# One transformer block: attention beside a recurrent branch, then a gated MLP

A Trainium2 kernel in Tile, and a series of changes to it. Each change is traced through the code, then its result is given.

The kernel normalises 2048 rows of width 1024, transposes them on TensorE into `F32R` high and low parts, and forms each projection as three products accumulated in PSUM. A recurrent branch (`lru`) and an attention branch with 8 query heads and 2 key heads follow, joined by an output projection, a second norm and a gated MLP. The stages are Python generators that `weave`, `run_all` and `advance` step in fixed proportions, so the code's order interleaves TensorE, ScalarE, VectorE, GpSimd and DMA work. Intermediate results such as `q_d`, `k_d` and `v_d` pass through DRAM. The framework places all semaphores from the recorded reads and writes, while pools with a fixed number of slots per tag limit how far the stages run ahead.

## The inputs

The reference program's inputs, by name, type and shape:

~~~text
x: float32 [1, 2048, 1024]
norm1_g: float32 [1, 1024]
w_in: float32 [1, 1024, 1792]
q_norm_g: float32 [1, 64]
k_norm_g: float32 [1, 64]
lru_conv_w: float32 [1, 4, 512]
lru_conv_b: float32 [1, 512]
wa_f: float32 [1, 8, 64, 64]
ba_f: float32 [1, 8, 64]
wx_f: float32 [1, 8, 64, 64]
bx_f: float32 [1, 8, 64]
lam_f: float32 [1, 512]
wa_b: float32 [1, 8, 64, 64]
ba_b: float32 [1, 8, 64]
wx_b: float32 [1, 8, 64, 64]
bx_b: float32 [1, 8, 64]
lam_b: float32 [1, 512]
w_out: float32 [1, 1024, 1024]
norm2_g: float32 [1, 1024]
w_up: float32 [1, 1024, 6144]
up_conv_w: float32 [1, 3, 6144]
up_conv_b: float32 [1, 6144]
w_down: float32 [1, 3072, 1024]
final_g: float32 [1024]
~~~

## The kernel

This version passes the check below. Parts that the changes do not touch are left out, as marked.

~~~python
import math
from contextlib import ExitStack
import numpy as np
import concourse.bass as bass
import concourse.tile as tile
from concourse import mybir
from concourse._compat import with_exitstack
F32 = mybir.dt.float32
F32R = mybir.dt.float32r
BF16 = mybir.dt.bfloat16
I32 = mybir.dt.int32
AF = mybir.ActivationFunctionType
ALU = mybir.AluOpType
AX = mybir.AxisListType
PSUM = bass.MemoryType.PSUM
DRAM = bass.MemoryType.DRAM
S = 2048
D = 1024
KT = 8
NB = 4
H = 8
KV = 2
HD = 64
CT = 4
FT = 24
EPS = 1e-6
HALO = 1026
NU = NB * H
def f32(ap):
    return ap.bitcast(F32)
def raw_bits(ap):
    return f32(ap) if ap.dtype == F32R else ap
def advance(g, n):
    for _ in range(n):
        next(g, None)
def tail_part(g, n):
    for _ in range(n):
        next(g, None)
        yield
def chain(*gens):
    for g in gens:
        yield from g
def run_all(*streams):
    live = [[g, 0, n] for g, n in streams if g is not None]
    while live:
        live.sort(key=lambda s: (s[1] + 1) / s[2])
        s = live[0]
        try:
            next(s[0])
            s[1] += 1
        except StopIteration:
            live.remove(s)
def weave(main, n, *sides):
    done = [0] * len(sides)
    for i in range(n):
        next(main, None)
        for j, (g, c, a, z) in enumerate(sides):
            due = min(c, max(0, -(-c * (i + 1 - a) // (z - a))))
            advance(g, due - done[j])
            done[j] = max(due, done[j])
    for _ in main:
        pass
@with_exitstack
def block_kernel(ctx, tc, x, g1, wqkv, wxy, qkg, rope, cw, cb, wg, bg, lam, w_out, g2,
                 w_up, ucw, ucb, w_down, gf, ident, out):
    nc = tc.nc
    ACT, DVE, POOL, PE, SP = nc.scalar, nc.vector, nc.gpsimd, nc.tensor, nc.sync
    def dma(out, in_, eng=SP):
        eng.dma_start(out=raw_bits(out), in_=raw_bits(in_))
    const = ctx.enter_context(tc.tile_pool(name="const", bufs=1))
    dram = ctx.enter_context(tc.tile_pool(name="dram", bufs=1, space=DRAM))
    def load_const(name, shape, src):
        t = const.tile(shape, F32, name=name)
        dma(out=t, in_=src)
        return t
    q_d = [dram.tile([2, H * HD, 512], F32R, name=f"q_d{c}") for c in range(NB)]
    k_d = [dram.tile([2, 128, 512], F32R, name=f"k_d{c}") for c in range(NB)]
    v_d = [dram.tile([128, 4, KV, 128], F32R, name=f"v_d{c}") for c in range(NB)]
    lru_d = [dram.tile([128, 4, S], F32, name=f"lru_d{ct}") for ct in range(CT)]
    o_d = [dram.tile([4, 128, 512], F32, name=f"o_d{c}") for c in range(NB)]
    sig_d = dram.tile([NB * 4, 2, 512], F32, name="sig_d")
    rin_d = dram.tile([NB * 4, 2, 512], F32, name="rin_d")
    last_d = dram.tile([2, 192, 512], F32, name="last_d")
    mx_d = [dram.tile([1, 512], F32R, name=f"mx_d{i}") for i in range(2)]
    x1_d = [dram.tile([4, 128, D], F32, name=f"x1_d{c}") for c in range(NB)]
    h2_d = [dram.tile([128, 2, D], F32R, name=f"h2_d{k}") for k in range(KT)]
    def rsqrt(pool, ss, n, scale, tag):
        v = pool.tile([128, n], F32, tag=f"{tag}v", name=f"{tag}v")
        y = pool.tile([128, n], F32, tag=f"{tag}y", name=f"{tag}y")
        t = pool.tile([128, n], F32, tag=f"{tag}t", name=f"{tag}t")
        DVE.tensor_scalar(v, ss, scale, EPS, ALU.mult, ALU.add)
        DVE.tensor_scalar(t.bitcast(I32), v.bitcast(I32), 1, None, ALU.arith_shift_right)
        DVE.tensor_scalar(y.bitcast(I32), t.bitcast(I32), -1, 0x5F3759DF, ALU.mult, ALU.add)
        for _ in range(3):
            DVE.tensor_tensor(out=t, in0=y, in1=y, op=ALU.mult)
            DVE.scalar_tensor_tensor(out=t, in0=t, scalar=-0.5, in1=v, op0=ALU.mult, op1=ALU.mult)
            DVE.scalar_tensor_tensor(out=y, in0=t, scalar=1.5, in1=y, op0=ALU.add, op1=ALU.mult)
        return y
    def split(hi, lo, src, e_hi, e_lo):
        if e_hi is ACT:
            ACT.activation(out=hi, in_=src, func=AF.Copy)
        elif e_hi is POOL:
            POOL.tensor_scalar(hi, src, 1.0, 1.0, ALU.mult, ALU.mult)
        else:
            DVE.tensor_copy(hi, src)
        e_lo.tensor_tensor(out=lo, in0=src, in1=f32(hi), op=ALU.subtract)
    def transposed_split(ps_pool, src, g, dst, e_hi):
        for k in range(KT):
            tp = ps_pool.tile([128, 512], F32, tag="tp", name="tp")
# ... lines 110 to 120 left out
    with tc.manual_schedule():
# ... lines 122 to 124 left out
        rstd1 = const.tile([128, 16], F32, name="rstd1")
        edge = const.tile([128, 2 * KT], F32R, name="edge")
        def opener(stack, side="left"):
            def pool(name, bufs, **kw):
                return stack.enter_context(tc.tile_pool(name=name, bufs=bufs, side=side, **kw))
            return pool
# ... lines 131 to 147 left out
        def load_x(b):
            xt[b] = []
            for r in range(4):
                t = xp.tile([128, D], F32, tag="x", name="x_t")
                dma(out=t, in_=x[(b * 4 + r) * 128:(b * 4 + r + 1) * 128, :])
                xt[b].append(t)
        def prep(b, first, eng):
            for r0 in (0, 2):
                if first:
                    ss = t2p.tile([128, 2], F32, tag="ss", name="ss")
                    for r in (r0, r0 + 1):
                        junk = t2p.tile([128, D], BF16, tag="gy", name="junk")
                        ACT.activation(out=junk, in_=xt[b][r], func=AF.Square, accum_out=ss[:, r - r0:r - r0 + 1])
                        yield
                    y = rsqrt(t2p, ss, 2, 1.0 / D, "r2")
                    DVE.tensor_copy(rstd1[:, b * 4 + r0:b * 4 + r0 + 2], y)
                for r in (r0, r0 + 1):
                    y = rstd1[:, b * 4 + r:b * 4 + r + 1]
                    if eng is ACT:
                        ACT.activation(out=xt[b][r], in_=xt[b][r], func=AF.Copy, scale=y)
                    else:
                        eng.tensor_scalar(xt[b][r], xt[b][r], y, 1.0, ALU.mult, ALU.mult)
                    yield
        def trans(b, after, e_hi):
            hT[b] = []
            def dst(k):
                p = hpx[-1] if b % 2 == 0 and k < (2 if len(hpx) < 2 else 1) else hp
                hi = p.tile([128, 512], F32R, tag="hi", name="h_hi")
                lo = p.tile([128, 512], F32R, tag="lo", name="h_lo")
                hT[b].append((hi, lo))
                return hi, lo, None
            yield from transposed_split(ps_t, xt.pop(b), g1_s, dst, e_hi)
            if after is not None:
                load_x(after)
        def products(n, mm, done, tg=None, ahead=2):
            if tg is None:
                for i in range(n):
                    for k in range(KT):
                        mm(i, k)
                        if k % 2 and k < KT - 1:
                            yield
                    done(i)
                    yield
                return
            if ahead == 2:
                advance(tg, 2)
            for i, k in ((0, 0), (1, 0), (2, 0), (0, 1), (1, 1), (2, 1), (3, 0), (3, 1)):
                mm(i, k)
                if i % 2:
                    yield
                if i + k == 3:
                    next(tg, None)
            next(tg, None)
            for k in range(2, KT - 2):
                for i in range(n):
                    mm(i, k)
                    if i % 2:
                        if i == n - 1:
                            next(tg, None)
                        yield
            for _ in tg:
                pass
            for i in range(n):
                mm(i, KT - 2)
                mm(i, KT - 1)
                done(i)
                yield
        wg_s = lw.tile([128, 4, CT, 128], F32, name="wg_s")
        bg_s = lw.tile([128, 4, CT], F32, name="bg_s")
        cw_s = lw.tile([128, CT, 4], F32, name="cw_s")
        cb_s = lw.tile([128, CT], F32, name="cb_s")
        lam_s = lw.tile([128, 2 * CT], F32, name="lam_s")
        w8 = lw.tile([128, 2 * CT], F32, name="w8")
        w8n = lw.tile([128, 2 * CT], F32, name="w8n")
        st = lw.tile([128, CT], F32, name="st")
        def decay():
            a1 = t1.tile([128, 2 * CT], F32, name="la")
            y = t1.tile([128, 2 * CT], F32, name="ly")
            z = t1.tile([128, 2 * CT], F32, name="lz")
            q = t1.tile([128, 2 * CT], F32, name="lq")
# ... lines 228 to 244 left out
        def lru(s, e, b):
# ... lines 246 to 248 left out
            for c0 in range(0, CT, 2):
                rt, it, us = {}, {}, {}
                both = [(ct, dr) for ct in (c0, c0 + 1) for dr in range(2)]
                def conv(ct):
                    xc = xcs[ct] = t1.tile([128, 512], F32, tag=f"xc{ct}", name="xc")
                    src = lambda j: xr[b, ct][:, o + j - 2:o + j - 2 + n]
                    POOL.tensor_scalar(xc[:, 0:n], src(0), cw_s[:, ct, 0:1], cb_s[:, ct:ct + 1], ALU.mult, ALU.add)
                    for j in range(1, 4):
                        DVE.scalar_tensor_tensor(out=xc[:, 0:n], in0=src(j), scalar=cw_s[:, ct, j:j + 1],
                                                 in1=xc[:, 0:n], op0=ALU.mult, op1=ALU.add)
                def gate(ct, g):
                    ps = ps_g.tile([128, 512], F32, tag="pg", name="pg")
                    PE.matmul(ps[:, 0:n], lhsT=wg_s[:, g, ct, :], rhs=xcs[ct][:, 0:n], start=True, stop=True)
                    d = t1.tile([128, 512], F32, tag=f"g{g}{ct % 2}", name="gate")
                    ACT.activation(out=d[:, 0:n], in_=ps[:, 0:n], func=AF.Sigmoid, bias=bg_s[:, g, ct:ct + 1])
                    return d
                def decays(ct, dr):
                    r = rt[ct, dr] = gate(ct, 2 * dr)
                    w = dr * CT + ct
                    u = us[ct, dr] = t1.tile([128, 512], F32, tag=f"u{dr}{ct % 2}", name="u")
                    ACT.activation(out=u[:, 0:n], in_=r[:, 0:n], func=AF.Tanh, scale=w8[:, w:w + 1])
                def inputs(ct, dr):
                    d = it[ct, dr] = gate(ct, 2 * dr + 1)
                    POOL.tensor_tensor(out=d[:, 0:n], in0=d[:, 0:n], in1=xcs[ct][:, 0:n], op=ALU.mult)
                def powers(ct, dr):
                    r, u, w = rt[ct, dr], us[ct, dr], dr * CT + ct
                    ACT.activation(out=r[:, 0:n], in_=r[:, 0:n], func=AF.Exp, scale=w8n[:, w:w + 1])
                    sq = t2p.tile([128, 512], F32, tag="sq", name="sq")
                    DVE.tensor_tensor(out=sq[:, 0:n], in0=r[:, 0:n], in1=r[:, 0:n], op=ALU.mult)
                    DVE.scalar_tensor_tensor(out=u[:, 0:n], in0=sq[:, 0:n], scalar=1.0, in1=u[:, 0:n],
                                             op0=ALU.add, op1=ALU.mult)
                def store(ct, dr):
# ... lines 281 to 286 left out
                    if dr == 0:
                        hf = t2p.tile([128, 512], F32, tag="hf", name="hf")
# ... lines 289 to 322 left out
        def lru_of(b):
            for s, e in pieces[b]:
                yield from lru(s, e, b)
# ... lines 326 to 331 left out
        def load_w(ct, e_hi=POOL, e_lo=POOL):
            raw = rawp.tile([128, KT, 128], F32, tag="raw", name="raw")
            dma(out=raw, in_=wxy[ct])
            wp = wxp if ct < CT else wyp
            hi = wp.tile([128, KT, 128], F32R, name=f"wx_hi{ct}")
            lo = wp.tile([128, KT, 128], F32R, name=f"wx_lo{ct}")
            split(hi, lo, raw, e_hi, e_lo)
            wx[ct] = hi, lo
        def project(b, ct0):
            ps = {}
            def mm(i, k):
                if i not in ps:
                    ps[i] = ps_m.tile([128, 512], F32, tag="pm", name="pm")
                w_hi, w_lo = wx[ct0 + i]
                hi, lo = hT[b][k]
                for n, (lh, rh) in enumerate(((w_hi, hi), (w_hi, lo), (w_lo, hi))):
                    PE.matmul(ps[i], lhsT=lh[:, k, :], rhs=rh, start=k == 0 and n == 0, stop=k == KT - 1 and n == 2)
            return ps, mm
        def emit_xr(b, tg, ahead=2):
            ps, mm = project(b, 0)
            def done(ct):
                t = xrp.tile([128, 517], F32, tag="xr", name="xr")
# ... lines 354 to 362 left out
        def emit_yr(b):
            ps, mm = project(b, CT)
            gy = {}
            def gelu(ct, src):
                ACT.activation(out=gy[ct], in_=src, func=AF.Gelu_apprx_tanh)
                dma(out=lru_d[ct][:, 3, b * 512:(b + 1) * 512], in_=gy[ct])
            def done(ct):
                if b < NB - 1:
                    gy[ct] = gyp.tile([128, 512], F32, tag="gy", name="gy")
# ... lines 372 to 375 left out
                elif ct % 2:
                    for c in (ct - 1, ct):
                        gy[c] = t2p.tile([128, 512], F32, tag="gy", name="gy")
# ... lines 379 to 396 left out
        def load_raw():
            cut = next(more, None)
            if cut:
                w = cut[1].stop - cut[1].start
                raws.append(rawp.tile([128, 1024 // w, w], F32, tag="raw", name="raw"))
                dma(out=raws[-1], in_=wqkv[:, cut[0], cut[1]])
        for b in range(NB - 1):
# ... lines 404 to 409 left out
            weave(emit_xr(b + 1, tg, 3), 16, (side, 18, 0, 16))
        phx.close()
        wqp = opener(phx)("a_wq", 1)
        wq_hi = wqp.tile([128, KT, 512], F32R, name="wq_hi")
        wq_lo = wqp.tile([128, KT, 512], F32R, name="wq_lo")
        def split_wq():
            for k in range(0, KT, 2):
                split(wq_hi[:, k:k + 2, :], wq_lo[:, k:k + 2, :], raws.pop(0), ACT, DVE)
                load_raw()
                yield
        tail = lru_of(NB - 1)
        weave(emit_yr(NB - 1), 16, (tail, 34, 0, 16), (prep(2, False, POOL), 4, 4, 16), (split_wq(), 4, 1, 13))
        phy.close()
        phk = ExitStack()
        with ExitStack() as ph:
            pool = opener(ph)
            wp = pool("a_w", 1)
            s1 = pool("a_s1", 1)
            sp_ = pool("a_s", 2)
            zps = [pool("a_z", 4)]
            phz, phh = ExitStack(), ExitStack()
            qkg_s = wp.tile([128, 2, HD], F32, name="qkg_s")
            dma(out=qkg_s, in_=qkg)
            wk_hi = wp.tile([128, KT, 256], F32R, name="wk_hi")
            wk_lo = wp.tile([128, KT, 256], F32R, name="wk_lo")
            def split_wk():
                for k in range(0, KT, 4):
                    split(wk_hi[:, k:k + 4, :], wk_lo[:, k:k + 4, :], raws.pop(0), ACT, DVE)
                    yield
                DVE.tensor_scalar(qkg_s[:, 0, :], qkg_s[:, 0, :], HD ** -0.5, None, ALU.mult)
            angles = {}
            def load_angles(b):
                angles[b] = s1.tile([128, 2, 4, HD], F32, tag="cs", name="cs")
                dma(out=angles[b], in_=rope[:, :, b * 4:b * 4 + 4, :])
            def tables(b):
                cs = angles.pop(b)
                tab = s1.tile([128, 2, 2, 4, HD], F32, tag="tab", name="tab")
                for i in range(2):
                    gcos = qkg_s[:, i:i + 1, :].to_broadcast([128, 4, HD])
                    POOL.tensor_tensor(out=tab[:, i, 0], in0=cs[:, 0], in1=gcos, op=ALU.mult)
                    for o in range(2):
                        gs = qkg_s[:, i:i + 1, 32 * (1 - o):32 * (1 - o) + 32].to_broadcast([128, 4, 32])
                        POOL.tensor_tensor(out=tab[:, i, 1, :, 32 * o:32 * o + 32],
                                           in0=cs[:, 1, :, 32 * o:32 * o + 32], in1=gs, op=ALU.mult)
                return tab
            zq_t, zk_t = {}, {}
            def kv_proj(b, tg=None):
                zk_t[b] = s1.tile([128, 4, 128], F32, tag="zk", name="zk_s")
                ssk = sp_.tile([128, 8], F32, tag="ssk", name="ssk")
                vhl = s1.tile([128, 4, KV, 128], F32R, tag="vhl", name="vhl")
                ps = {}
                def mm(r, k):
                    if r not in ps:
                        ps[r] = (ps_k if ps_k and r < 2 else ps_m).tile([128, 512], F32, tag="pm", name="zk")[:, 0:256]
                    hi, lo = hT[b][k]
                    for n, (lh, rh) in enumerate(((hi, wk_hi), (hi, wk_lo), (lo, wk_hi))):
                        PE.matmul(ps[r], lhsT=lh[:, r * 128:(r + 1) * 128], rhs=rh[:, k, :],
                                  start=k == 0 and n == 0, stop=k == KT - 1 and n == 2)
                def done(r):
                    sq = sp_.tile([128, 512], F32, tag="sq", name="sq")
                    ACT.activation(out=sq[:, 0:128], in_=ps[r][:, 0:128], func=AF.Square)
                    ACT.activation(out=zk_t[b][:, r, :], in_=ps[r][:, 0:128], func=AF.Copy)
                    vps = ps[r][:, 128:256].rearrange("p (g d) -> p g d", d=HD)
                    ACT.activation(out=vhl[:, r, :, 64:128], in_=vps, func=AF.Copy)
                    DVE.tensor_reduce(out=ssk[:, r * 2:r * 2 + 2],
                                      in_=sq[:, 0:128].rearrange("p (h d) -> p h d", d=HD), axis=AX.X, op=ALU.add)
                    DVE.tensor_tensor(out=vhl[:, r, :, 0:64], in0=vps, in1=f32(vhl[:, r, :, 64:128]), op=ALU.subtract)
                    if r == 3:
                        dma(out=v_d[b], in_=vhl)
                        zk_t[b, "y"] = rsqrt(sp_, ssk, 8, 1.0 / HD, "r8")
                yield from products(4, mm, done, tg)
            def to_dram(zs, d, pp=None, tp=None):
                if tp is None:
                    tp = ps_t.tile([128, 512], F32, tag="tp", name="tz")
                for r in range(4):
                    PE.transpose(tp[:, r * 128:(r + 1) * 128], zs[r], idn)
                t = (pp or sp_).tile([128, 2, 512], F32R, tag="plo" if pp else "t", name="t")
                split(t[:, 0], t[:, 1], tp, ACT, DVE)
                dma(out=d.rearrange("e p q -> p e q"), in_=t)
            def k_rope(b, tab):
                z = zk_t[b].rearrange("p r (h d) -> p (r h) d", d=HD)
                DVE.tensor_tensor(out=z, in0=z, in1=zk_t[b, "y"].rearrange("p (h o) -> p h o", o=1).to_broadcast([128, 8, HD]),
                                  op=ALU.mult)
                t2 = sp_.tile([128, 4, KV, HD], F32, tag="sq", name="t2")
                z4 = zk_t[b].rearrange("p r (h d) -> p r h d", d=HD)
                for o in range(2):
                    sin = tab[:, 1, 1, :, 32 * o:32 * o + 32].rearrange("p r (u d) -> p r u d", u=1)
                    DVE.tensor_tensor(out=t2[:, :, :, 32 * o:32 * o + 32], in0=z4[:, :, :, 32 * (1 - o):32 * (1 - o) + 32],
                                      in1=sin.to_broadcast([128, 4, KV, 32]), op=ALU.mult)
                cos = tab[:, 1, 0].rearrange("p r (u d) -> p r u d", u=1)
                DVE.tensor_tensor(out=z4, in0=z4, in1=cos.to_broadcast([128, 4, KV, HD]), op=ALU.mult)
                DVE.tensor_tensor(out=z4, in0=z4, in1=t2, op=ALU.add)
                yield
            def k_out(b):
                to_dram([zk_t[b][:, r, :] for r in range(4)], k_d[b])
                yield
            def q_proj(b, tg=None):
                ssq = sp_.tile([128, 32], F32, tag="ssq", name="ssq")
                zq_t[b] = []
                ps = {}
                def mm(r, k):
                    if r not in ps:
                        ps[r] = ps_m.tile([128, 512], F32, tag="pm", name="zq")
                    hi, lo = hT[b][k]
                    for n, (lh, rh) in enumerate(((hi, wq_hi), (hi, wq_lo), (lo, wq_hi))):
                        PE.matmul(ps[r], lhsT=lh[:, r * 128:(r + 1) * 128], rhs=rh[:, k, :],
                                  start=k == 0 and n == 0, stop=k == KT - 1 and n == 2)
                def done(r):
                    sq = sp_.tile([128, 512], F32, tag="sq", name="sq")
                    ACT.activation(out=sq, in_=ps[r], func=AF.Square)
                    z = zps[1 - b % 2].tile([128, 512], F32, tag="zq", name="zq_s")
                    ACT.activation(out=z, in_=ps[r], func=AF.Copy)
                    DVE.tensor_reduce(out=ssq[:, r * 8:r * 8 + 8], in_=sq.rearrange("p (h d) -> p h d", d=HD),
                                      axis=AX.X, op=ALU.add)
                    zq_t[b].append(z)
                    if r % 2:
                        zq_t[b, r // 2] = rsqrt(sp_, ssq[:, r * 8 - 8:r * 8 + 8], 16, 1.0 / HD, "r16")
                yield from products(4, mm, done, tg)
            def q_post(b, tab):
                for r0 in (0, 2):
                    y = zq_t[b, r0 // 2].rearrange("p (r h o) -> p r h o", r=2, o=1)
                    zs = [zq_t[b][r].rearrange("p (h d) -> p h d", d=HD) for r in (r0, r0 + 1)]
                    t2 = [sp_.tile([128, 8, HD], F32, tag="sq", name="t2") for _ in range(2)]
                    for i, z in enumerate(zs):
                        DVE.tensor_tensor(out=z, in0=z, in1=y[:, i].to_broadcast([128, 8, HD]), op=ALU.mult)
                    for i, e in ((0, POOL), (1, DVE)):
                        sin = tab[:, 0, 1, r0 + i, :].rearrange("p (u o d) -> p u o d", u=1, o=2)
                        e.tensor_tensor(out=t2[i].rearrange("p h (o d) -> p h o d", o=2),
                                        in0=zs[i].rearrange("p h (o d) -> p h o d", o=2)[:, :, ::-1, :],
                                        in1=sin.to_broadcast([128, 8, 2, 32]), op=ALU.mult)
                    for i, z in enumerate(zs):
                        cos = tab[:, 0, 0, r0 + i, :].rearrange("p (u d) -> p u d", u=1)
                        DVE.tensor_tensor(out=z, in0=z, in1=cos.to_broadcast([128, 8, HD]), op=ALU.mult)
                    for i in (1, 0):
                        DVE.tensor_tensor(out=zs[i], in0=zs[i], in1=t2[i], op=ALU.add)
                    yield
            def q_out(b, pp=None, tp=None):
                for p in range(4):
                    to_dram([zq_t[b][r][:, p * 128:(p + 1) * 128] for r in range(4)],
                            q_d[b][:, p * 128:(p + 1) * 128, :], pp, tp and tp())
                    yield
            def idle(n):
                for _ in range(n):
                    yield
            tabs = {}
            def load_kv(b):
                cols = slice(b * 512, (b + 1) * 512)
                for g in range(KV):
                    dma(out=ka[g][0:64, cols], in_=k_d[b][0, g * 64:(g + 1) * 64, :])
                    dma(out=ka[g][64:128, cols], in_=k_d[b][1, g * 64:(g + 1) * 64, :])
                    dma(out=kb[g][0:64, cols], in_=k_d[b][0, g * 64:(g + 1) * 64, :])
                dma(out=vt[:, b * 4:(b + 1) * 4, :, 0:128], in_=v_d[b])
            ps_k = None
            load_angles(3)
            weave(q_proj(3), 16, (tail, 35, 0, 16), (split_wk(), 3, 4, 14))
            weave(kv_proj(3), 16)
            tabs[3] = tables(3)
            load_angles(2)
            phr.close()
            rpool = opener(phk, "right")
            kvp = rpool("c_kv", 1)
            kc_ = rpool("c_k", 1)
            qp = rpool("c_q", 3)
            zps.append(opener(phz, "right")("a_z2", 4))
            phq = ExitStack()
            ps_k = opener(phq, "right")("a_pk", 2, space=PSUM)
            hpx.append(opener(phh)("a_hx", 1))
            ka = [kvp.tile([128, S], F32R, name=f"ka{g}") for g in range(KV)]
            kb = [kvp.tile([65, S], F32R, name=f"kb{g}") for g in range(KV)]
            vt = kvp.tile([128, 16, KV, 130], F32R, name="vt")
# ... lines 580 to 582 left out
            AHEAD = 12
            order = [(c, j) for c in range(NB - 1, -1, -1) for j in range(H)]
            zz = [kc_.tile([128, 4], F32R, name=f"zz{i}") for i in range(2)]
            ones = kc_.tile([128, 65], F32, name="ones")
            ones_r = kc_.tile([128, 66], F32R, name="ones_r")
            qa, qb = {}, {}
            def load_q(u):
                if u >= NU:
                    return
                c, j = order[u]
                a = qp.tile([128, 512], F32R, tag="qa", name="qa")
                bq = qp.tile([65, 512], F32R, tag="qb", name="qb")
                hd = slice(j * 64, (j + 1) * 64)
                dma(out=a[0:64], in_=q_d[c][0, hd, :])
                dma(out=a[64:128], in_=q_d[c][0, hd, :])
                dma(out=bq[0:64], in_=q_d[c][1, hd, :])
                qa[u], qb[u] = a, bq
# ... lines 600 to 603 left out
            def group(u):
                return order[u][1] // 4
            mxt = [kc_.tile([128, 4, 4], F32, name=f"mxt{i}") for i in range(2)]
            def max_step(m):
                u, i = divmod(m, 8)
                if u >= NU:
                    return
                qt, kp = divmod(i, 2) if u else (i % 4, i // 4)
                kp = 1 - kp
                if m >= AHEAD:
                    pair = ps_mx.tile([128, 2, 512], F32, tag="mx", name="mx")
                for i2 in (1, 0):
                    kc = 2 * kp + i2
                    ps = pair[:, i2] if m >= AHEAD else ps_m.tile([128, 512], F32, tag="pm", name="mx")
                    PE.matmul(ps, lhsT=qa[u].rearrange("p (q t) -> p t q", t=4)[:, qt],
                              rhs=ka[group(u)][:, kc * 512:(kc + 1) * 512], start=True, stop=True)
                    if m < AHEAD:
                        DVE.tensor_reduce(out=mxt[u % 2][:, qt, kc:kc + 1], in_=ps, axis=AX.X, op=ALU.max)
                if m >= AHEAD:
                    DVE.tensor_reduce(out=mxt[u % 2][:, qt, 2 * kp:2 * kp + 2], in_=pair, axis=AX.X, op=ALU.max)
                if i == 7:
                    DVE.tensor_reduce(out=zz[u % 2], in_=mxt[u % 2], axis=AX.X, op=ALU.max, negate=True)
            def max_store(u):
                if u < NU:
                    dma(out=mx_d[u % 2].rearrange("o (p t) -> (o p) t", t=4), in_=zz[u % 2])
            def max_row(u):
                if u < NU:
                    dma(out=qb[u][64:65, :], in_=mx_d[u % 2])
            def load_k(b):
                load_kv(b)
                yield
            def prefill():
                for m in range(AHEAD):
                    max_step(m)
                    if m == 7:
                        max_store(0)
                    yield
            for b in (2, 1):
                weave(q_proj(b, trans(b, b - 1, ACT)), 16,
                      (chain(k_rope(b + 1, tabs[b + 1]), k_out(b + 1), q_post(b + 1, tabs[b + 1])), 4, 0, 14))
                load_kv(b + 1)
                tabs[b] = tables(b)
                load_angles(b - 1)
                weave(kv_proj(b), 16, (q_out(b + 1), 4, 3, 15), (prep(b - 1, False, ACT), 4, 2, 14))
            phq.close()
            ps_mx = opener(phk, "right")("c_pmx", 1, space=PSUM)
            ps_k = None
            weave(kv_proj(0, trans(0, None, ACT)), 16,
                  (chain(k_rope(1, tabs[1]), k_out(1), q_post(1, tabs[1])), 4, 0, 14))
            tabs[0] = tables(0)
            load_kv(1)
            load_q(0)
            load_q(1)
            pre, post = prefill(), q_post(0, tabs[0])
            weave(q_proj(0), 16, (k_rope(0, tabs[0]), 1, 0, 1), (q_out(1), 4, 2, 8), (chain(k_out(0), load_k(0)), 2, 8, 9),
                  (pre, 4, 1, 8), (pre, 4, 13, 16), (post, 1, 9, 10))
            advance(post, 1)
            max_row(0)
            run_all((pre, 4))
            phh.close()
        phx.close()
        ph1.close()
        phw = ExitStack()
        pool = opener(phw)
        wop = pool("d_w", 1)
        lp = pool("d_l", 2)
        mlps = {1: pool("d_ml", 1)}
        mps = {1: pool("d_m", 1)}
        wo_hi = wop.tile([128, KT, D], F32R, name="wo_hi")
        wo_lo = wop.tile([128, KT, D], F32R, name="wo_lo")
        stb = wop.tile([128, CT], F32, name="stb")
        def split_wo():
            for k in range(KT):
                raw = lp.tile([128, D], F32, tag="l", name="raw")
# ... lines 678 to 688 left out
        def mix_parts(v):
            cols = slice(v * 256, (v + 1) * 256)
            def load(ct):
                t = lp.tile([128, 4, 256], F32, tag="l", name="l")
                dma(out=t, in_=lru_d[ct][:, :, cols])
                return t
            def parts(pool, src, t):
                hi = pool.tile([128, 256], F32R, tag=f"mh{t}", name="mh")
                lo = pool.tile([128, 256], F32R, tag=f"ml{t}", name="ml")
                split(hi, lo, src, ACT, DVE)
                return hi, lo
# ... lines 700 to 702 left out
            if early:
                o4 = ops_[-1].tile([128, 4, 256], F32, tag="l", name="o_t")
                dma(out=o4, in_=o_d[c][:, :, half * 256:half * 256 + 256].rearrange("k p q -> p k q"))
            yield
            def lru_part(ct):
                a, bq, hf, gy = (ld[ct][:, i, :] for i in range(4))
                hb = lp.tile([128, 256], F32, tag="hb", name="hb")
# ... lines 710 to 720 left out
            if not early:
# ... lines 722 to 724 left out
                o4 = lp.tile([128, 4, 256], F32, tag="l", name="o_t")
# ... lines 726 to 735 left out
        with ExitStack() as ph:
            pool = opener(ph)
            pp = pool("c_p", 2)
            php = pool("c_ph", 4)
            plp = pool("c_pl", 3)
            ap_ = pool("c_acc", 2)
            fp = pool("c_f", 1)
            fp2 = None
            ps_ab = pool("c_pab", 1, space=PSUM)
            ps_s = pool("c_ps", 2, space=PSUM)
            sps, pfs, probs, acc, pa, pb, parts = {}, {}, {}, {}, {}, {}, {}
            def score(m):
                u, i = divmod(m, 8)
                if u >= NU:
                    return
                g = group(u)
                ps = ps_s.tile([128, 2, 512], F32, tag="s", name="s")
                for h in range(2):
                    keys = slice((2 * i + h) * 128, (2 * i + h + 1) * 128)
                    PE.matmul(ps[:, h], lhsT=ka[g][:, keys], rhs=qa[u], start=True, stop=False)
                    PE.matmul(ps[:, h], lhsT=kb[g][:, keys], rhs=qb[u], start=False, stop=True)
                sps[m] = ps
            def prob(m):
                if m >= 8 * NU:
                    return
                ps = sps.pop(m)
                p_hi = php.tile([128, 2, 512], F32R, tag="phi", name="phi")
                p = pp.tile([128, 2, 512], F32, tag="p", name="p")
                ACT.activation(out=p_hi, in_=ps, func=AF.Exp)
                ACT.activation(out=p, in_=ps, func=AF.Exp)
                pfs[m] = p, p_hi
            def prob_lo(m):
                p, p_hi = pfs.pop(m)
                p_lo = plp.tile([128, 2, 512], F32R, tag="plo", name="plo")
                DVE.tensor_tensor(out=p_lo, in0=p, in1=f32(p_hi), op=ALU.subtract)
                probs[m] = (p_hi, p_lo)
            def pv_hi(m):
                u, i = divmod(m, 8)
                p_hi = probs[m][0]
                if i == 0:
                    pa[u] = ps_ab.tile([128, 512], F32, tag="a", name="a")
                    acc[u] = ap_.tile([128, 512], F32, tag="acc", name="acc")
# ... lines 778 to 788 left out
            def pv_lo(m):
                u, i = divmod(m, 8)
                p_lo = probs.pop(m)[1]
                if i == 0:
                    pb[u] = ps_ab.tile([65, 512], F32, tag="b", name="b")
# ... lines 794 to 798 left out
            def finish(u):
# ... lines 800 to 803 left out
                e = pool.tile([128, 512], F32, tag=f"a{half}", name="fa")
                z = pool.tile([128, 512], F32, tag=f"b{half}", name="fb")
# ... lines 806 to 814 left out
                if half == 0:
                    y = fp.tile([128, 512], F32, tag="y", name="y")
# ... lines 817 to 824 left out
                yield
                POOL.tensor_tensor(out=e0, in0=e0, in1=y, op=ALU.add)
                sc = fp.tile([128, 8], F32, tag="sc", name="sc")
                dma(out=sc, in_=sig_d[w].rearrange("h (p q) -> (h p) q", q=8))
                yield
                POOL.tensor_tensor(out=e0, in0=e0, in1=z0, op=ALU.add)
                DVE.reciprocal(out=sc, in_=sc)
                yield
# ... lines 833 to 835 left out
                rr = fp.tile([128, 512], F32, tag="rr", name="rr")
                for half in range(2):
                    dma(out=rr[half * 64:half * 64 + 64], in_=rin_d[w, half:half + 1, :].to_broadcast([64, 512]))
                yield
                yield
# ... lines 841 to 844 left out
            late = q_out(0, plp, lambda: ps_s.tile([128, 2, 512], F32, tag="s", name="tz")[:, 0])
            def attention():
                nonlocal fp2
                score(0)
                prob(0)
                ends = []
                for m in range(8 * NU):
                    u, i = divmod(m, 8)
                    if i == 0:
                        load_q(u + 2)
                    if u and i == 0:
                        pv_hi(m - 1)
                        ends = ends[-1:] + [finish(u - 1)]
                    if u and i == 1:
                        pv_lo(m - 2)
                    if i == 4:
                        max_store(u + 1)
                    if i == 5:
                        max_row(u + 1)
                    for g in ends:
                        next(g, None)
                    if 2 <= m < 6:
                        next(late)
                    if m == 6:
                        phz.close()
                        fp2 = opener(phk, "right")("c_f2", 2)
                    score(m + 1)
                    max_step(m + AHEAD)
                    prob_lo(m)
                    prob(m + 1)
                    if i:
                        pv_hi(m - 1)
                    if m > 1 and i != 1:
                        pv_lo(m - 2)
                    yield
                m = 8 * NU
                pv_lo(m - 2)
                pv_hi(m - 1)
                pv_lo(m - 1)
                for g in ends:
                    yield from g
                yield from finish(NU - 1)
            att = attention()
            advance(att, 40)
            run_all((split_wo(), 48), (tail_part(att, 204), 204))
            run_all((att, 18), (mix_parts(2 * NB - 1), 16))
# ... lines 891 to 904 left out
        h2 = {1: [h2p.tile([128, 2, HALO], F32R, tag=f"h{k}", name="h2") for k in range(KT)]}
        NV = 2 * NB
        xt, x1t = {}, {}
        def load_x(n):
            if n >= 0:
                xt[n] = xp.tile([128, D], F32, tag="x", name="x_t")
                dma(out=xt[n], in_=x[n * 128:(n + 1) * 128, :])
        def emit_out(v):
            ss = sp_.tile([128, 2], F32, tag="ss", name="ss")
            x1t[v] = []
            for r in range(2):
                n0 = 2 * v + 1 - r
                rows = slice((1 - r) * 128, (2 - r) * 128)
                ps = [ps_m.tile([128, 512], F32, tag="po", name="po") for _ in range(2)]
# ... lines 919 to 931 left out
                junk = sp_.tile([128, D], BF16, tag="junk", name="junk")
# ... lines 933 to 939 left out
        def finish_last():
            w = 3
            a, y, b, rr = (hs.tile([128, 512], F32, tag="st", name="fl") for _ in range(4))
            sc = sp_.tile([128, 8], F32, tag="sc", name="sc")
# ... lines 944 to 961 left out
        def emit_h2(v):
            src = x1t.pop(v)
            for k0 in range(0, KT, 2):
                tp = ps_t.tile([128, 2, 256], F32, tag="tp", name="tp")
# ... lines 966 to 969 left out
                for j in range(2):
                    k = k0 + j
                    if v < 4:
                        st_ = hs.tile([128, 2, 256], F32R, tag="st", name="st")
# ... lines 974 to 994 left out
        for v in range(NV - 1, -1, -1):
# ... lines 996 to 998 left out
            if v == 0:
                u_lo = xp.tile([128, KT, 128], F32R, tag="x", name="u_lo")
                raw = ops_[-1].tile([128, 4, 256], F32, tag="l", name="raw").rearrange("p a (b c) -> p (a b) c", b=2)
# ... lines 1002 to 1019 left out
            if v == 0:
                u_hi = xp.tile([128, KT, 128], F32R, tag="x", name="u_hi")
# ... lines 1022 to 1033 left out
        with ExitStack() as ph:
# ... lines 1035 to 1045 left out
            ucw_s = cp.tile([128, 2 * FT, 3], F32, name="ucw_s")
            ucb_s = cp.tile([128, 2 * FT], F32, name="ucb_s")
            gf_s = cp.tile([128, D], F32, name="gf_s")
            steps = [(h, f) for h in (1, 0) for f in range(FT)]
            wts, wds, uts, daccs, gts = {}, {}, {}, {1: [], 0: []}, {}
            def load_w(i):
# ... lines 1052 to 1055 left out
                for t in (f, FT + f):
# ... lines 1057 to 1059 left out
                    raw = rawp.tile([128, KT, 128], F32, tag="raw", name="raw")
                    dma(out=raw, in_=w_up[t])
                    hi = wup.tile([128, KT, 128], F32R, tag=f"uh{t // FT}", name="uh")
                    lo = wup.tile([128, KT, 128], F32R, tag=f"ul{t // FT}", name="ul")
                    split(hi, lo, raw, POOL if i else ACT, POOL)
                    wts[i].append((hi, lo))
            def load_wd(i):
# ... lines 1067 to 1069 left out
                raw = rawp.tile([128, D], F32, tag="raw", name="raw")
                dma(out=raw, in_=w_down[f])
                hi = wdp.tile([128, D], F32R, tag="dh", name="dh")
                lo = wdp.tile([128, D], F32R, tag="dl", name="dl")
                split(hi, lo, raw, POOL, POOL)
                wds[i] = (hi, lo)
            def load_h():
                h2[0] = []
                for k in range(KT):
                    t = h2p.tile([128, 2, HALO], F32R, tag=f"h{k}", name="h2")
# ... lines 1080 to 1085 left out
            def load_d(h, r):
                t = dp.tile([128, D], F32, tag=f"d{r}", name="dacc")
                dma(out=t, in_=x1_d[2 * h + r // 4][r % 4])
                daccs[h].append(t)
            def down(i, r):
# ... lines 1091 to 1095 left out
                for j in range(2):
                    cols = slice(j * 512, (j + 1) * 512)
                    ps = ps_d.tile([128, 512], F32, tag="d", name="d")
# ... lines 1099 to 1102 left out
            def square(h, r):
                if r == 0:
                    sums[h] = se.tile([128, 8], F32, tag="ss", name="ss")
                junk = se.tile([128, D], BF16, tag="junk", name="junk")
                ACT.activation(out=junk, in_=daccs[h][r], func=AF.Square, accum_out=sums[h][:, r:r + 1])
            def inv_rms(h, r0, n):
                rs[h, r0] = rsqrt(se, sums[h][:, r0:r0 + n], n, 1.0 / D, f"r{n}")
            def final(h, r0, r, e=None):
                d = daccs[h][r]
                y = rs[h, r0][:, r - r0:r - r0 + 1]
                o = op.tile([128, D], F32, tag="o", name="o_t")
# ... lines 1114 to 1120 left out
            def up(i, t):
                h, f = steps[i]
                whi, wlo = wts[i][t]
                ps = ps_u[t].tile([128, 3, 512], F32, tag=f"u{t}", name="pu")
# ... lines 1125 to 1132 left out
                y = yp.tile([128, HALO], F32, tag="y", name="y")
                ACT.activation(out=y.rearrange("p (j n) -> p j n", n=342), in_=ps[:, :, 0:342], func=AF.Copy)
                u = up_.tile([128, D], F32, tag=f"u{t}", name="u")
# ... lines 1136 to 1148 left out
            def gate(i):
                if i < 0:
                    return
                u = uts.pop((i, 1))[1]
                DVE.tensor_tensor(out=u, in0=uts.pop((i, 0))[1], in1=u, op=ALU.mult)
                ghi = gp.tile([128, D], F32R, tag="gh", name="gh")
                glo = gp.tile([128, D], F32R, tag="gl", name="gl")
                split(ghi, glo, u, ACT, DVE)
                gts[i] = (ghi, glo)
# ... lines 1158 to 1179 left out
            LAG = 2
# ... lines 1181 to 1250 left out
def kernel(**inputs):
# ... lines 1252 to 1256 left out
    AW, KW, LW = 512, 128, 512
# ... lines 1258 to 1293 left out
    for name, v in arrays.items():
        v = np.ascontiguousarray(v)
        feed[f"in_{name}"] = v
        args.append(nc.dram_tensor(f"in_{name}", v.shape, mybir.dt.from_np(v.dtype), kind="ExternalInput").ap())
    args.append(nc.dram_tensor("out_0", (S, D), F32, kind="ExternalOutput").ap())
# ... lines 1299 to 1303 left out
~~~

## The check

Each version is built for the chip and then run in the instruction-level simulator with its race detector on. The run must end, and the outputs must be finite and agree with the reference within bounds. A version can fail by a data race (a PSUM bank conflict among them), a semaphore race, a deadlock, NaN or inf, wrong values, a read of memory that it has not written, or a refusal by the build. The simulator fills memory that was never written with NaN and refuses most reads of bytes that still belong to an earlier tile. Tile gives a tile its slot at its first write; tiles of one tag take their slots in the order in which the code first writes them, while other ready work may be reordered; a deadlock over slots is found when the kernel is built.

## Change 1, to the kernel above

~~~diff
--- before.py
+++ after.py
@@ -437,12 +437,9 @@
                     split(wk_hi[:, k:k + 4, :], wk_lo[:, k:k + 4, :], raws.pop(0), ACT, DVE)
                     yield
                 DVE.tensor_scalar(qkg_s[:, 0, :], qkg_s[:, 0, :], HD ** -0.5, None, ALU.mult)
-            angles = {}
-            def load_angles(b):
-                angles[b] = s1.tile([128, 2, 4, HD], F32, tag="cs", name="cs")
-                dma(out=angles[b], in_=rope[:, :, b * 4:b * 4 + 4, :])
             def tables(b):
-                cs = angles.pop(b)
+                cs = s1.tile([128, 2, 4, HD], F32, tag="cs", name="cs")
+                dma(out=cs, in_=rope[:, :, b * 4:b * 4 + 4, :])
                 tab = s1.tile([128, 2, 2, 4, HD], F32, tag="tab", name="tab")
                 for i in range(2):
                     gcos = qkg_s[:, i:i + 1, :].to_broadcast([128, 4, HD])
@@ -460,7 +457,7 @@
                 ps = {}
                 def mm(r, k):
                     if r not in ps:
-                        ps[r] = (ps_k if ps_k and r < 2 else ps_m).tile([128, 512], F32, tag="pm", name="zk")[:, 0:256]
+                        ps[r] = (ps_k or ps_m).tile([128, 512], F32, tag="pm", name="zk")[:, 0:256]
                     hi, lo = hT[b][k]
                     for n, (lh, rh) in enumerate(((hi, wk_hi), (hi, wk_lo), (lo, wk_hi))):
                         PE.matmul(ps[r], lhsT=lh[:, r * 128:(r + 1) * 128], rhs=rh[:, k, :],
@@ -540,13 +537,13 @@
                     for i, z in enumerate(zs):
                         cos = tab[:, 0, 0, r0 + i, :].rearrange("p (u d) -> p u d", u=1)
                         DVE.tensor_tensor(out=z, in0=z, in1=cos.to_broadcast([128, 8, HD]), op=ALU.mult)
-                    for i in (1, 0):
-                        DVE.tensor_tensor(out=zs[i], in0=zs[i], in1=t2[i], op=ALU.add)
-                    yield
-            def q_out(b, pp=None, tp=None):
+                    for i, z in enumerate(zs):
+                        DVE.tensor_tensor(out=z, in0=z, in1=t2[i], op=ALU.add)
+                    yield
+            def q_out(b):
                 for p in range(4):
                     to_dram([zq_t[b][r][:, p * 128:(p + 1) * 128] for r in range(4)],
-                            q_d[b][:, p * 128:(p + 1) * 128, :], pp, tp and tp())
+                            q_d[b][:, p * 128:(p + 1) * 128, :])
                     yield
             def idle(n):
                 for _ in range(n):
@@ -560,11 +557,9 @@
                     dma(out=kb[g][0:64, cols], in_=k_d[b][0, g * 64:(g + 1) * 64, :])
                 dma(out=vt[:, b * 4:(b + 1) * 4, :, 0:128], in_=v_d[b])
             ps_k = None
-            load_angles(3)
             weave(q_proj(3), 16, (tail, 35, 0, 16), (split_wk(), 3, 4, 14))
             weave(kv_proj(3), 16)
             tabs[3] = tables(3)
-            load_angles(2)
             phr.close()
             rpool = opener(phk, "right")
             kvp = rpool("c_kv", 1)
@@ -643,24 +638,24 @@
                       (chain(k_rope(b + 1, tabs[b + 1]), k_out(b + 1), q_post(b + 1, tabs[b + 1])), 4, 0, 14))
                 load_kv(b + 1)
                 tabs[b] = tables(b)
-                load_angles(b - 1)
-                weave(kv_proj(b), 16, (q_out(b + 1), 4, 3, 15), (prep(b - 1, False, ACT), 4, 2, 14))
+                weave(kv_proj(b), 16, (q_out(b + 1), 4, 0, 14), (prep(b - 1, False, ACT), 4, 2, 14))
             phq.close()
             ps_mx = opener(phk, "right")("c_pmx", 1, space=PSUM)
             ps_k = None
             weave(kv_proj(0, trans(0, None, ACT)), 16,
                   (chain(k_rope(1, tabs[1]), k_out(1), q_post(1, tabs[1])), 4, 0, 14))
+            load_kv(1)
             tabs[0] = tables(0)
-            load_kv(1)
             load_q(0)
             load_q(1)
             pre, post = prefill(), q_post(0, tabs[0])
-            weave(q_proj(0), 16, (k_rope(0, tabs[0]), 1, 0, 1), (q_out(1), 4, 2, 8), (chain(k_out(0), load_k(0)), 2, 8, 9),
-                  (pre, 4, 1, 8), (pre, 4, 13, 16), (post, 1, 9, 10))
+            weave(q_proj(0), 16, (chain(k_rope(0, tabs[0]), k_out(0), load_k(0)), 3, 0, 3), (q_out(1), 4, 3, 11),
+                  (pre, 8, 4, 16), (post, 1, 9, 10))
             advance(post, 1)
             max_row(0)
-            run_all((pre, 4))
+            run_all((q_out(0), 4), (pre, 4))
             phh.close()
+            phz.close()
         phx.close()
         ph1.close()
         phw = ExitStack()
@@ -740,7 +735,7 @@
             plp = pool("c_pl", 3)
             ap_ = pool("c_acc", 2)
             fp = pool("c_f", 1)
-            fp2 = None
+            fp2 = pool("c_f2", 2)
             ps_ab = pool("c_pab", 1, space=PSUM)
             ps_s = pool("c_ps", 2, space=PSUM)
             sps, pfs, probs, acc, pa, pb, parts = {}, {}, {}, {}, {}, {}, {}
@@ -842,9 +837,7 @@
                 yield
                 dma(out=o_d[c][p], in_=e0)
                 yield
-            late = q_out(0, plp, lambda: ps_s.tile([128, 2, 512], F32, tag="s", name="tz")[:, 0])
             def attention():
-                nonlocal fp2
                 score(0)
                 prob(0)
                 ends = []
@@ -863,11 +856,6 @@
                         max_row(u + 1)
                     for g in ends:
                         next(g, None)
-                    if 2 <= m < 6:
-                        next(late)
-                    if m == 6:
-                        phz.close()
-                        fp2 = opener(phk, "right")("c_f2", 2)
                     score(m + 1)
                     max_step(m + AHEAD)
                     prob_lo(m)
~~~

The change loads the rope angles inside `tables`, puts all four `kv_proj` accumulators in `ps_k` while it is open, moves `q_out(0)` ahead of attention, closes `phz` there and opens `c_f2` with the other attention pools. Two things are to be checked: whether four accumulators can take turns in the two `a_pk` slots, and whether `q_out(0)` reads rows that `q_post(0)` has finished, before `phz.close()`.

`kv_proj(2)` and `kv_proj(1)` pass no `tg`, so `products` runs `for i in range(n)` outside `for k in range(KT)`. Row `i` gets its 8 × 3 matmuls, and `done(i)` issues every reader of `ps[i]` (the Square, two Copies and the subtraction) before `mm(i + 1, 0)` asks for a tile. Rows 2 and 3 take the slots of rows 0 and 1, whose readers wait only for instructions issued earlier. `kv_proj(0, trans(0, None, ACT))` does open four rows together, but `ps_k = None` stands before it, so it draws from `ps_m`. Two slots suffice.

`q_proj(0)` takes four steps per row, so `done(1)` falls at i = 7 and `done(3)` at i = 15. `(post, 1, 9, 10)` runs the `r0` 0 half at i = 9, and `advance(post, 1)` runs the `r0` 2 half after the weave. Only then does `run_all((q_out(0), 4), (pre, 4))` issue the transposes, ordered behind the adds as reads after writes. `run_all` exhausts `q_out(0)`, so every reader of `zps[1]`, the pool `a_z2`, is issued before `phz.close()`.

Verdict: it passes the check.

Result: the version passed the check.

## Change 2, on top of change 1

~~~diff
--- before.py
+++ after.py
@@ -475,12 +475,11 @@
                         dma(out=v_d[b], in_=vhl)
                         zk_t[b, "y"] = rsqrt(sp_, ssk, 8, 1.0 / HD, "r8")
                 yield from products(4, mm, done, tg)
-            def to_dram(zs, d, pp=None, tp=None):
-                if tp is None:
-                    tp = ps_t.tile([128, 512], F32, tag="tp", name="tz")
+            def to_dram(zs, d):
+                tp = ps_t.tile([128, 512], F32, tag="tp", name="tz")
                 for r in range(4):
                     PE.transpose(tp[:, r * 128:(r + 1) * 128], zs[r], idn)
-                t = (pp or sp_).tile([128, 2, 512], F32R, tag="plo" if pp else "t", name="t")
+                t = sp_.tile([128, 2, 512], F32R, tag="t", name="t")
                 split(t[:, 0], t[:, 1], tp, ACT, DVE)
                 dma(out=d.rearrange("e p q -> p e q"), in_=t)
             def k_rope(b, tab):
@@ -529,11 +528,11 @@
                     t2 = [sp_.tile([128, 8, HD], F32, tag="sq", name="t2") for _ in range(2)]
                     for i, z in enumerate(zs):
                         DVE.tensor_tensor(out=z, in0=z, in1=y[:, i].to_broadcast([128, 8, HD]), op=ALU.mult)
-                    for i, e in ((0, POOL), (1, DVE)):
                         sin = tab[:, 0, 1, r0 + i, :].rearrange("p (u o d) -> p u o d", u=1, o=2)
-                        e.tensor_tensor(out=t2[i].rearrange("p h (o d) -> p h o d", o=2),
-                                        in0=zs[i].rearrange("p h (o d) -> p h o d", o=2)[:, :, ::-1, :],
-                                        in1=sin.to_broadcast([128, 8, 2, 32]), op=ALU.mult)
+                        POOL.tensor_tensor(out=t2[i].rearrange("p h (o d) -> p h o d", o=2),
+                                           in0=z.rearrange("p h (o d) -> p h o d", o=2)[:, :, ::-1, :],
+                                           in1=sin.to_broadcast([128, 8, 2, 32]), op=ALU.mult)
+                    yield
                     for i, z in enumerate(zs):
                         cos = tab[:, 0, 0, r0 + i, :].rearrange("p (u d) -> p u d", u=1)
                         DVE.tensor_tensor(out=z, in0=z, in1=cos.to_broadcast([128, 8, HD]), op=ALU.mult)
~~~

The change drops the optional arguments of `to_dram`, gives both sine products of `q_post` to GpSimd, and adds a `yield` between them and the cosine products. Two things are to be checked: whether the step counts passed to `weave` and `advance` run every `q_post` to its end, and whether both `t2` tiles can hold the `sq` slots across the new `yield` without blocking `done`.

Each `q_post` now yields twice per `r0`, four times in all. The chains with `4, 0, 14` give one step to `k_rope`, one to `k_out` and two to `q_post`; `post` also gets two. The `r0` 2 half never runs, so `q_out` stores rows 2 and 3 neither scaled nor rotated. That wrong value needs a built kernel to appear, and slots are settled at the build.

`sp_ = pool("a_s", 2)` gives `sq` two slots. In `weave(q_proj(0), 16, ...)`, `(post, 1, 9, 10)` steps at i = 9, writes both `t2` tiles and stops at the new `yield`: no slot is free. `done(2)` falls at i = 11 and its Square writes another `sq`. The adds that read `t2` come from `advance(post, 1)`, after the weave.

The stages stand under `tc.manual_schedule()`, read here as keeping each engine's instructions in the code's order, and the Trainium skill, "PSUM — Partial Sum Buffer", calls VectorE's queue strict FIFO. The reduce in `done(2)` is ahead of the adds and waits for the Square; the Square waits for a slot; both slots wait for the adds.

Verdict: it deadlocks.

Result: the version deadlocked.

~~~text
DeadlockException: Deadlock detected!
Tile sq_4343 (needed by I-4344, InstActivation from kernel.py::515) is waiting for a slot of tag 'sq' (without tag= or offset=, a tile's tag is its name) of pool 'a_s' (bufs=2); all of that tag's slots are held by t2_4319, t2_4320.
Tile mx_4367 (needed by I-4368, InstMatmult from kernel.py::612) is waiting for a slot of tag 'pm' of pool 'ps_m' (bufs=4); all of that tag's slots are held by mx_4348, mx_4351, zq_4291, zq_4354.
If the tiles on a line above must be live at the same time, raise bufs= for their tag or give some of them another tag.
  line 1286, in kernel: with tile.TileContext(nc) as tc:
~~~

## Change 3, to the kernel above

~~~diff
--- before.py
+++ after.py
@@ -171,7 +171,7 @@
         def trans(b, after, e_hi):
             hT[b] = []
             def dst(k):
-                p = hpx[-1] if b % 2 == 0 and k < (2 if len(hpx) < 2 else 1) else hp
+                p = hpx[-1] if b % 2 == 0 and k < 2 else hp
                 hi = p.tile([128, 512], F32R, tag="hi", name="h_hi")
                 lo = p.tile([128, 512], F32R, tag="lo", name="h_lo")
                 hT[b].append((hi, lo))
@@ -427,7 +427,8 @@
             s1 = pool("a_s1", 1)
             sp_ = pool("a_s", 2)
             zps = [pool("a_z", 4)]
-            phz, phh = ExitStack(), ExitStack()
+            phz = ExitStack()
+            phh = ExitStack()
             qkg_s = wp.tile([128, 2, HD], F32, name="qkg_s")
             dma(out=qkg_s, in_=qkg)
             wk_hi = wp.tile([128, KT, 256], F32R, name="wk_hi")
~~~

The change makes `trans` take the `hi` and `lo` tiles of the first two `k` from `hpx[-1]` for every even `b`, and creates `phz` and `phh` on separate lines. Two things are to be checked: whether `a_hx` has a slot for each tile that `q_proj` and `kv_proj` still have to read, and whether `phz` and `phh` still open and close their pools in the same order.

`hpx.append(opener(phh)("a_hx", 1))` runs before the loop `for b in (2, 1)`, so `hpx[-1]` is then a pool with one slot for tag `hi` and one for `lo`. In `trans(2, 1, ACT)`, `b % 2 == 0` and `k < 2` send both `k` = 0 and `k` = 1 there. The `hi` of `k` = 0 takes the only slot. It is read by every `mm(r, 0)` of `q_proj(2)` and again by every `mm(r, 0)` of `kv_proj(2)`, which the code issues after `q_proj(2)`.

`q_proj(2)` issues `mm(0, 1)` as its fourth `mm` call, and this needs the `hi` of `k` = 1. The Trainium skill, "PSUM — Partial Sum Buffer", says that matmuls start and complete in program order. So the `hi` of `k` = 1 waits for the slot, the slot waits for `mm(3, 0)` of `kv_proj(2)`, and that stands behind `mm(0, 1)` of `q_proj(2)`, which waits for the `hi` of `k` = 1. The circle is closed.

`phz` and `phh` remain two separate `ExitStack` objects with the same opens and closes, so the split line alters nothing.

Verdict: it deadlocks.

Result: the version deadlocked.

~~~text
DeadlockException: Deadlock detected!
Tile h_hi_2985 (needed by I-2987, InstActivation from kernel.py::114) is waiting for a slot of tag 'hi' of pool 'a_hx' (bufs=1); all of that tag's slots are held by h_hi_2976.
If the tiles on a line above must be live at the same time, raise bufs= for their tag or give some of them another tag.
  line 1300, in kernel: with tile.TileContext(nc) as tc:
~~~

## Change 4, on top of change 1

~~~diff
--- before.py
+++ after.py
@@ -475,12 +475,11 @@
                         dma(out=v_d[b], in_=vhl)
                         zk_t[b, "y"] = rsqrt(sp_, ssk, 8, 1.0 / HD, "r8")
                 yield from products(4, mm, done, tg)
-            def to_dram(zs, d, pp=None, tp=None):
-                if tp is None:
-                    tp = ps_t.tile([128, 512], F32, tag="tp", name="tz")
+            def to_dram(zs, d):
+                tp = ps_t.tile([128, 512], F32, tag="tp", name="tz")
                 for r in range(4):
                     PE.transpose(tp[:, r * 128:(r + 1) * 128], zs[r], idn)
-                t = (pp or sp_).tile([128, 2, 512], F32R, tag="plo" if pp else "t", name="t")
+                t = sp_.tile([128, 2, 512], F32R, tag="t", name="t")
                 split(t[:, 0], t[:, 1], tp, ACT, DVE)
                 dma(out=d.rearrange("e p q -> p e q"), in_=t)
             def k_rope(b, tab):
@@ -529,11 +528,10 @@
                     t2 = [sp_.tile([128, 8, HD], F32, tag="sq", name="t2") for _ in range(2)]
                     for i, z in enumerate(zs):
                         DVE.tensor_tensor(out=z, in0=z, in1=y[:, i].to_broadcast([128, 8, HD]), op=ALU.mult)
-                    for i, e in ((0, POOL), (1, DVE)):
                         sin = tab[:, 0, 1, r0 + i, :].rearrange("p (u o d) -> p u o d", u=1, o=2)
-                        e.tensor_tensor(out=t2[i].rearrange("p h (o d) -> p h o d", o=2),
-                                        in0=zs[i].rearrange("p h (o d) -> p h o d", o=2)[:, :, ::-1, :],
-                                        in1=sin.to_broadcast([128, 8, 2, 32]), op=ALU.mult)
+                        POOL.tensor_tensor(out=t2[i].rearrange("p h (o d) -> p h o d", o=2),
+                                           in0=z.rearrange("p h (o d) -> p h o d", o=2)[:, :, ::-1, :],
+                                           in1=sin.to_broadcast([128, 8, 2, 32]), op=ALU.mult)
                     for i, z in enumerate(zs):
                         cos = tab[:, 0, 0, r0 + i, :].rearrange("p (u d) -> p u d", u=1)
                         DVE.tensor_tensor(out=z, in0=z, in1=cos.to_broadcast([128, 8, HD]), op=ALU.mult)
~~~

The change drops the optional arguments of `to_dram` and issues both sine products of `q_post` on GpSimd, each directly after the scaling of its `z`. Two things are to be checked: whether each `t2` is computed from the scaled `z` before the cosine product overwrites it, and whether the two `sq` slots that `t2` takes are freed before `done` or `k_rope` needs them.

In one pass over `zs`, VectorE scales `z` in place and GpSimd then writes `t2[i]` from that same `z`. The cosine products are issued in the following loop and overwrite `z`. The sine product is therefore a read after the scaling and before the overwrite, and the framework orders both across the engines. `z`, `t2` and `tab` lie in SBUF, which GpSimd can reach. The callers of `to_dram` pass two arguments, so the shorter signature fits.

`sq` has two slots, and `t2` takes both. The products and adds that use them are issued in the same step, with no `yield` between. In the chains with `4, 0, 14`, `k_rope` steps at i = 0 and `q_post` at i = 7 and i = 10, while `done` runs at i = 12 to 15. In `q_proj(0)`, `k_rope` steps at i = 0, `done` at 3, 7, 11 and 15, and `post` at 9 and after the weave. Each step issues the last reader of its `sq` tiles before the next step writes one, so every wait points backwards in the code.

Verdict: it passes the check.

Result: the version passed the check.

## Change 5, on top of change 4

~~~diff
--- before.py
+++ after.py
@@ -532,6 +532,7 @@
                         POOL.tensor_tensor(out=t2[i].rearrange("p h (o d) -> p h o d", o=2),
                                            in0=z.rearrange("p h (o d) -> p h o d", o=2)[:, :, ::-1, :],
                                            in1=sin.to_broadcast([128, 8, 2, 32]), op=ALU.mult)
+                    yield
                     for i, z in enumerate(zs):
                         cos = tab[:, 0, 0, r0 + i, :].rearrange("p (u d) -> p u d", u=1)
                         DVE.tensor_tensor(out=z, in0=z, in1=cos.to_broadcast([128, 8, HD]), op=ALU.mult)
@@ -641,15 +642,15 @@
             ps_mx = opener(phk, "right")("c_pmx", 1, space=PSUM)
             ps_k = None
             weave(kv_proj(0, trans(0, None, ACT)), 16,
-                  (chain(k_rope(1, tabs[1]), k_out(1), q_post(1, tabs[1])), 4, 0, 14))
+                  (chain(k_rope(1, tabs[1]), k_out(1), q_post(1, tabs[1])), 6, 0, 14))
             load_kv(1)
             tabs[0] = tables(0)
             load_q(0)
             load_q(1)
             pre, post = prefill(), q_post(0, tabs[0])
             weave(q_proj(0), 16, (chain(k_rope(0, tabs[0]), k_out(0), load_k(0)), 3, 0, 3), (q_out(1), 4, 3, 11),
-                  (pre, 8, 4, 16), (post, 1, 9, 10))
-            advance(post, 1)
+                  (pre, 8, 4, 16), (post, 2, 9, 13))
+            advance(post, 2)
             max_row(0)
             run_all((q_out(0), 4), (pre, 4))
             phh.close()
~~~

The change adds a `yield` in `q_post` between the sine and cosine products, and raises the step counts of the `kv_proj(0)` chain and of `post`. Two things are to be checked: whether every `weave` that drives a `q_post`, including those in the `b` loop, runs it to its end, and whether `done` in `q_proj(0)` can get an `sq` slot while `post` is suspended holding `t2`.

`q_post` now has four yields. The `kv_proj(0)` chain with `6, 0, 14` gives 1 + 1 + 4 steps, and `post` gets 2 + 2, so `q_post(1)` and `q_post(0)` end. The `b` loop keeps `4, 0, 14`: `q_post(3)` and `q_post(2)` get two steps and never reach `r0` 2, so `q_out` stores their rows 2 and 3 unfinished. That fault shows only in values, after a build.

For `(post, 2, 9, 13)` the due count is ceil(2(i − 8)/4): 1 at i = 9 and 10, then 2 at i = 11. At i = 9 both `t2` tiles take the two `sq` slots and `post` suspends. At i = 11 `weave` calls `next(main, None)` before the sides, so `done(2)` is issued ahead of the adds that read `t2`.

Each engine is again taken to keep the code's order, as `tc.manual_schedule()` is read here, and VectorE's queue is strict FIFO (the Trainium skill, "PSUM — Partial Sum Buffer"). The Square of `done(2)` needs an `sq` slot; the slots need the adds; the adds stand behind the reduce of `done(2)`, which needs the Square.

Verdict: it deadlocks.

Result: the version deadlocked.

~~~text
DeadlockException: Deadlock detected!
Tile sq_4353 (needed by I-4354, InstActivation from kernel.py::515) is waiting for a slot of tag 'sq' (without tag= or offset=, a tile's tag is its name) of pool 'a_s' (bufs=2); all of that tag's slots are held by t2_4329, t2_4330.
Tile mx_4381 (needed by I-4382, InstMatmult from kernel.py::612) is waiting for a slot of tag 'pm' of pool 'ps_m' (bufs=4); all of that tag's slots are held by mx_4358, mx_4361, zq_4301, zq_4368.
If the tiles on a line above must be live at the same time, raise bufs= for their tag or give some of them another tag.
  line 1286, in kernel: with tile.TileContext(nc) as tc:
~~~
